# A change to a kernel

A Trainium2 kernel in raw Bass. Each change is traced through the code before it is run; then its result is given, and at the end why.

## The inputs

From the reference program:

~~~python
D_MODEL = 1024
BATCH = 1
SEQ = 512
DEPTH = 1
A_HEADS = 8
A_KV_HEADS = 2
A_HEAD_DIM = 64
WINDOW = 128
BLOCK = 128
N_BUCKETS = 32
MAX_DISTANCE = 128
B_HEADS = 4
B_KEY_DIM = 64
B_VAL_DIM = 128
B_RANK = 16
GATE_TAU = 16.0
CHUNK = 64
N_GROUPS = 4
EXPERTS_PER_GROUP = 8
TOP_K = 2
D_EXPERT = 256
EPS = 1e-6
NEG_INF = -1e30
IN_SPLITS = (
    A_HEADS * A_HEAD_DIM,
    A_KV_HEADS * A_HEAD_DIM,
    A_KV_HEADS * A_HEAD_DIM,
    B_HEADS * B_KEY_DIM,
    B_HEADS * B_KEY_DIM,
    B_HEADS * B_VAL_DIM,
    B_HEADS * B_VAL_DIM,
    B_RANK,
    D_MODEL,
    D_MODEL,
)
IN_WIDTH = sum(IN_SPLITS)
kernel_name = "hybrid_swa_gla_hier_moe_encoder"
_drawn_inputs = setup_inputs
def setup_inputs(seed: int = 0) -> dict:
    key = jax.random.key(seed)
    ks = jax.random.split(key, 22)
    f32 = jnp.float32
    def nrm(k, shape, scale):
        return jax.random.normal(k, shape, f32) * scale
    bk = B_HEADS * B_KEY_DIM
    return {
        "x": nrm(ks[0], (BATCH, SEQ, D_MODEL), 1.0),
        "w_in": nrm(ks[1], (DEPTH, D_MODEL, IN_WIDTH), D_MODEL ** -0.5),
        "rel_bias": nrm(ks[2], (N_BUCKETS, A_HEADS), 0.5),
        "attn_sink": nrm(ks[3], (DEPTH, A_HEADS), 0.5),
        "gla_wr_fwd": nrm(ks[4], (DEPTH, B_RANK, bk), B_RANK ** -0.5),
        "gla_br_fwd": nrm(ks[5], (DEPTH, bk), 0.1),
        "gla_wr_bwd": nrm(ks[6], (DEPTH, B_RANK, bk), B_RANK ** -0.5),
        "gla_br_bwd": nrm(ks[7], (DEPTH, bk), 0.1),
        "gla_norm": 1.0 + nrm(ks[8], (DEPTH, B_VAL_DIM), 0.01),
        "w_branch_a": nrm(ks[9], (DEPTH, A_HEADS * A_HEAD_DIM, D_MODEL), (A_HEADS * A_HEAD_DIM) ** -0.5),
        "w_branch_b": nrm(ks[10], (DEPTH, B_HEADS * B_VAL_DIM, D_MODEL), (B_HEADS * B_VAL_DIM) ** -0.5),
        "w_out": nrm(ks[11], (DEPTH, D_MODEL, D_MODEL), D_MODEL ** -0.5),
        "norm_mix": 1.0 + nrm(ks[12], (DEPTH, D_MODEL), 0.01),
        "norm_ffn": 1.0 + nrm(ks[13], (DEPTH, D_MODEL), 0.01),
        "router_group_w": nrm(ks[14], (DEPTH, D_MODEL, N_GROUPS), D_MODEL ** -0.5),
        "router_group_b": nrm(ks[15], (DEPTH, N_GROUPS), 0.01),
        "router_expert_w": nrm(ks[16], (DEPTH, D_MODEL, N_GROUPS * EXPERTS_PER_GROUP), D_MODEL ** -0.5),
        "router_expert_b": nrm(ks[17], (DEPTH, N_GROUPS * EXPERTS_PER_GROUP), 0.01),
        "expert_w_gate": nrm(ks[18], (DEPTH, N_GROUPS, EXPERTS_PER_GROUP, D_MODEL, D_EXPERT), D_MODEL ** -0.5),
        "expert_w_up": nrm(ks[19], (DEPTH, N_GROUPS, EXPERTS_PER_GROUP, D_MODEL, D_EXPERT), D_MODEL ** -0.5),
        "expert_w_down": nrm(ks[20], (DEPTH, N_GROUPS, EXPERTS_PER_GROUP, D_EXPERT, D_MODEL), D_EXPERT ** -0.5),
        "norm_final": 1.0 + nrm(ks[21], (D_MODEL,), 0.01),
    }
def setup_inputs(seed=0):
    import zlib
    import numpy as np
    out = dict(_drawn_inputs(seed))
    spreads = {}
    factors = {'attn_sink': 28.272,
     'gla_br_bwd': 2.861,
     'gla_norm': 17.917,
     'router_group_b': 44.267,
     'router_expert_b': 14.642,
     'norm_final': 30.056,
     'rel_bias': 2.855,
     'norm_ffn': 4.923}
    for name, (base, spread) in spreads.items():
        noise = np.random.default_rng([zlib.crc32(name.encode()), seed]).standard_normal(out[name].shape)
        drawn = base * np.exp(spread * noise) if base else spread * noise
        out[name] = __import__('jax').numpy.asarray(drawn.astype(out[name].dtype))
    for name, factor in factors.items():
        out[name] = (out[name] * factor).astype(out[name].dtype)
    return out
~~~

## The kernel

This version passes the check below. Parts that the changes do not touch are left out, as marked.

~~~python
import math
from contextlib import ExitStack
import numpy as np
import concourse.bass as bass
from concourse import mybir
F32 = mybir.dt.float32
F32R = mybir.dt.float32r
BF16 = mybir.dt.bfloat16
I32 = mybir.dt.int32
U32 = mybir.dt.uint32
ALU = mybir.AluOpType
ACT = mybir.ActivationFunctionType
AX = mybir.AxisListType.X
P = 128
SEQ = 512
D = 1024
NT = SEQ // P
KC = D // P
# ... lines 19 to 23 left out
GH, GK, GV, RANK = 4, 64, 128, 16
HALF = P // 2
TAU = 16.0
NG, NE = 4, 8
EXPERTS = NG * NE
FE = 256
# ... lines 30 to 35 left out
BG_AT = BV_AT + GH * GV
R_AT = BG_AT + GH * GV
NGRP = 4
GW = TOKW // NGRP
GATE_A, GATE_B = TOK0 + TOKW, TOK0 + TOKW + D
SLOTS = 64
PAIRS = EXPERTS // 2
LAST = PAIRS - 2
# ... lines 44 to 46 left out
CONST = {}
# ... lines 48 to 50 left out
    CONST[_name] = (_at, _at + _w)
    _at += _w
CONST_W = _at
IDENT = CONST["ident"][0]
# ... lines 55 to 89 left out
def hybrid_encoder(nc, x, w_in, rel_bias, attn_sink, wr_f, br_f, wr_b, br_b, gla_norm, w_a, w_b, w_out,
# ... lines 91 to 93 left out
    z_dram = nc.dram_tensor("expert_rows", (2 * SEQ, D), F32).ap()
    v_dram = nc.dram_tensor("bias_by_distance", (HEADS, 512), F32).ap()
    ctx = ExitStack()
    with ctx:
        def sb(name, shape, dt=F32):
            return ctx.enter_context(nc.sbuf_tensor(name, shape, dt))
        def sem(name):
            return ctx.enter_context(nc.semaphore(name))
        def place_at(at, name, width, dt=F32):
            with ExitStack() as gap:
# ... lines 104 to 112 stand in the diff
        gcol = sb("gcol", [P, KC])
        row_norms = sb("row_norms", [P, 6, NT])
        ss, rstd, ss2, rstd2, ss3, rstd3 = (row_norms[:, i_, :] for i_ in range(6))
        softmax = sb("softmax", [P, 4, 2])
        mx, nmx, den, esk = (softmax[:, i_, :] for i_ in range(4))
        dec = sb("dec", [P, GH, 2 * NT])
        between = sb("between", [P, GH, NT - 1])
        oss, ors = sb("oss", [P, NT, GH]), sb("ors", [P, NT, GH])
        half = sb("half", [P, GH])
        lg = sb("lg", [P, NT, NG + EXPERTS])
# ... lines 123 to 136 left out
        WSLOT = 2 * (3 * D * FE) // P
        PART = WSLOT // 6
        XH, XL = 0, KC * 512
        YA = XL + KC * 512
# ... lines 141 to 165 left out
        JOBW = KC * GW
# ... lines 167 to 191 left out
        MG = at_
        mg = v3(place_at(at_, "merged", KC * 512), 512)
        at_ += KC * 512
        YB = at_
# ... lines 196 to 225 left out
        turned_lg = place_at(YA + 2 * WSLOT + D, "turned_logits", SEQ)
        BOTH = HALF + NG + EXPERTS
        LT_BANK = {0: 0, 2: 2, 3: 4}
        both_halves = place_at(YA + 2 * WSLOT + D + SEQ, "both_halves", NG + EXPERTS)
        slot01 = place_at(YA, "slots01", 2 * WSLOT)
        slot2a, slot2b = place_at(MG, "slot2a", 2 * PART), place_at(RING2, "slot2b", 5 * PART)
        slot2c, slot2d = place_at(YA + 2 * WSLOT, "slot2c", PART), place_at(XL + 2 * D, "slot2d", PART)
        slot2e = place_at(2 * D, "slot2e", PART)
        assert YA + 2 * WSLOT + PART <= MG
        assert RING2 + 4 * PART >= END_ALL
# ... lines 236 to 245 stand in the diff
                      [(n_, 1), (n_, 2), (n_ + 1, 0)] if n_ + 1 < PAIRS else [(n_, 1), (n_, 2)])
# ... lines 247 to 258 stand in the diff
        xgT = v3(place_at(0, "xgT", D), P)
        y_sb = place_at(D, "y", D)[:, :]
        h_silu, h_sb = place_at(SMALL, "h_silu", FE)[:, :], place_at(SMALL + FE, "h_sb", FE)[:, :]
        hT = v3(place_at(SMALL + 2 * FE, "hT", 2 * P), P)
        zt = place_at(YA + WSLOT, "zt", NT * 2 * D)[:, :].rearrange("p (t w n) -> p t w n", t=NT, w=2)
        gfin = place_at(YA + WSLOT + NT * 2 * D, "gfin", D)[:, :]
        junk3 = place_at(YA + WSLOT + NT * 2 * D + D, "squares3", D)
        ylast = [[place_at(MG + (2 * i_ + j_) * D, f"ylast{i_}{j_}", D, F32R)[:, :] for j_ in range(2)] for i_ in range(2)]
        spare = YA + WSLOT + NT * 2 * D + 2 * D
        owner = v3(place_at(spare, "owner", 2 * SEQ, F32R), SEQ)
        two_rows = place_at(spare + 2 * SEQ, "two_rows", P // 2)[:, :]
        assert spare + 2 * SEQ + P // 2 <= YA + 2 * WSLOT
# ... lines 271 to 275 left out
        TABLE, WEIGHTS = slice(256, 384), slice(384, 512)
# ... lines 277 to 299 left out
        m_in = [[s[f"{m}{k}"] for m in ("gate_in", "up_in", "down_in")] for k in range(4)]
# ... lines 301 to 311 left out
        def job_view(w, J):
            n = {"q": 256, "k": P, "tok": GW}[jobs[J][0]]
            at = (J % 2) * JOBW
# ... lines 315 to 337 left out
        def unit_used(eng, u):
            kind, side, j = units[u]
            if kind == "gate":
                eng.wait_ge(s["gate_done"], KC * side + j + 1)
            elif kind == "branch":
# ... lines 343 to 353 stand in the diff
        block = ctx.enter_context(nc.Block())
        def key_blocks(b):
            return list(range(max(0, b - 1), min(NT, b + 2)))
# ... lines 357 to 359 left out
        TOK_HALVES = {i: k for k, i in enumerate(i for i in range(NI - 1) if i not in QUIET)}
        assert len(TOK_HALVES) == 6 * NT
# ... lines 362 to 364 left out
        FB, TB, SCB = (5, 6), (4, 0), (7, 1)
# ... lines 366 to 376 left out
        def _(sp):
            def small_loads():
                wr_v = wr[0:RANK, :].rearrange("r (h d k) -> r d h k", h=GH, d=2)
                br_v = wr[RANK:RANK + 1, :].rearrange("r (h d k) -> r d h k", h=GH, d=2)
                small = [(wr_v[:, 0], wr_f.rearrange("r (h k) -> r h k", h=GH)),
                         (wr_v[:, 1], wr_b.rearrange("r (h k) -> r h k", h=GH)),
# ... lines 383 to 389 stand in the diff
                         (rb[:, NG:], re_b.partition_broadcast(P))]
                for dst, src in small:
                    sp.dma_start(dst, src).then_inc(s["small_in"], 16)
            for t in range(NT):
                sp.dma_start(x_in[:, t, :], x[t * P:(t + 1) * P, :]).then_inc(s[f"rows_in{t}"], 16)
                if t == 0:
                    sp.dma_start(K["ident"], c_mat[:, IDENT:IDENT + P]).then_inc(s["ident_in"], 16)
            for k in range(2 * len(jobs)):
# ... lines 398 to 400 left out
                if k == RAWS:
# ... lines 402 to 404 left out
                    sp.dma_start(cst[:, IDENT + P:], c_mat[:, IDENT + P:]).then_inc(s["const_in"], 16)
                    sp.dma_start(cst[:, 0:IDENT], c_mat[:, 0:IDENT]).then_inc(s["const_in"], 16)
# ... lines 407 to 413 left out
                else:
                    at = K0 if what[0] == "k" else TOK0 + GW * what[1]
                    n = P if what[0] == "k" else GW
                    sp.dma_start(dst, w_rows[:, cs, at:at + n]).then_inc(raw1_in[k % RAWS], 16)
            def load_unit(u):
# ... lines 419 to 422 left out
                if kind == "gate":
                    at = (GATE_A, GATE_B)[side] + P * j
                    sp.dma_start(dst.rearrange("p (c n) -> p c n", c=KC), w_rows[:, :, at:at + P]).then_inc(to, 16)
# ... lines 426 to 431 left out
                        sp.dma_start(d4[kv * DH:(kv + 1) * DH, :, :], rows.rearrange("(g d) n -> d g n", d=DH)).then_inc(to, 16)
                else:
                    sp.dma_start(dst.rearrange("p (c n) -> p c n", c=4),
# ... lines 435 to 441 stand in the diff
                    for e in range(2):
                        sp.dma_start(ring[EXTRA[2 * m + e]], (g_rows, u_rows, d_rows)[m][:, bass.ds(2 * pair + e, 1), :].rearrange(
                            "p e n -> p (e n)")).then_inc(m_in[1][m], 16)
# ... lines 445 to 451 stand in the diff
            for u in range(2):
                load_unit(u)
            for i in range(ZERO_PIECES):
# ... lines 455 to 458 left out
            load_part(6)
# ... lines 460 to 462 left out
            sp.wait_ge(s["br_done"], KC)
            sp.dma_start(gffn, norm_ffn.partition_broadcast(P)).then_inc(s["gain_in"], 16)
            for u in range(FREE, len(units)):
# ... lines 466 to 481 stand in the diff
            sp.wait_ge(s["lo_done"], HALVES + len(units))
            load_part(18)
            store_rows(0)
# ... lines 485 to 487 left out
            for t in range(2, NT):
                load_part(16 + t - 2)
                store_rows(t)
            sp.wait_ge(s["rl_done"], 4)
            load_part(21)
            sp.wait_ge(s["rl_done"], 6)
            load_part(19)
# ... lines 495 to 500 stand in the diff
                sp.wait_ge(s["g_done"], h + 1)
                for e in range(2):
                    load_half(R + e, h)
            for q in range(R + 2, 6 * PAIRS):
                n, m, _ = order[q - R]
                used(m, n)
                load_part(q)
            sp.wait_ge(s["act_done"], 1)
            again = sp.value_load(acti[0:1, (ROUNDS - 1) * PAIRS:(ROUNDS - 1) * PAIRS + 1], min_val=0, max_val=1)
            with sp.If(again > 0):
                used(2, LAST - 1)
                done = sp.alloc_register("sp_pairs_done")
                sp.reg_mov(done, 0)
                with sp.Fori(0, ROUNDS - 1) as r:
                    with sp.Fori(0, PAIRS) as j:
                        act_ = sp.value_load(acti[0:1, bass.ds(PAIRS * r + j, 1)], min_val=0, max_val=1)
                        with sp.If(act_ > 0):
                            n = LAST + sp.snap(done, min_val=0, max_val=P)
                            load_extra(j, lambda m: used(m, n - 1))
                            sp.reg_add(done, done, 1)
            sp.wait_ge(s["moe_done"], 1)
            for t in range(NT):
                rows = z_dram[2 * P * t:2 * P * (t + 1), :].rearrange("(p w) n -> p w n", w=2)
                if t < 2:
                    sp.dma_start(zt[:, t], rows).then_inc(s[f"rows_in{t}"], 16)
                else:
                    rows = z_dram[2 * P * t:2 * P * (t + 1), :].rearrange("(i p) n -> p i n", i=2)
                    sp.dma_start(zt[:, t], rows).then_inc(s[f"rows_in{t}"], 16)
            sp.dma_start(gfin, norm_final.partition_broadcast(P)).then_inc(s["gain_in"], 16)
            for t in range(NT):
                sp.wait_ge(s["f_last"], t + 1)
                sp.dma_start(out[t * P:(t + 1) * P, :], x2[:, t, :]).then_inc(s["out_done"], 16)
            sp.wait_ge(s["out_done"], 16 * NT)
        @block.gpsimd
        def _(pool):
# ... lines 536 to 539 left out
            def inverse_root(dst, sums, n):
                nc.gpsimd.tensor_scalar(dst, sums, 1.0 / n, EPS, ALU.mult, ALU.add).then_inc(s["mean_done"], 1)
# ... lines 542 to 544 left out
            for t in range(NT):
                pool.wait_ge(s["ssA_done"], t + 1)
                inverse_root(rstd[:, t:t + 1], ss[:, t:t + 1], D).then_inc(s["rstd_done"], 1)
# ... lines 548 to 561 left out
            for b in range(NT):
                pool.wait_ge(s["o_sq"], b + 1)
                inverse_root(ors[:, b, :], oss[:, b, :], GV).then_inc(s["rstd_done"], 1)
            for t in range(NT):
                pool.wait_ge(s["ssA_done"], NT + t + 1)
                inverse_root(rstd2[:, t:t + 1], ss2[:, t:t + 1], D).then_inc(s["rstd_done"], 1)
# ... lines 568 to 598 left out
            for n in range(LAST):
                if n + 2 < PAIRS - 1:
                    gather(n + 2, n + 2, n % 2, True)
                else:
                    pool.wait_ge(s["dn_done"], 2 * (LAST - 1))
                    nc.gpsimd.memset(xg_last, 0.0).then_inc(s["xg_zero"], 1)
# ... lines 605 to 607 left out
            for k in range(2):
                pool.wait_ge(s[f"scattered{k}"], 16 * (LAST // 2))
            again = pool.value_load(acti[0:1, (ROUNDS - 1) * PAIRS:(ROUNDS - 1) * PAIRS + 1], min_val=0, max_val=1)
            with pool.If(again > 0):
# ... lines 612 to 615 left out
                with pool.Fori(0, ROUNDS - 1) as r:
                    with pool.Fori(0, PAIRS) as j:
                        act_ = pool.value_load(acti[0:1, bass.ds(PAIRS * r + j, 1)], min_val=0, max_val=1)
                        with pool.If(act_ > 0):
# ... lines 620 to 625 left out
                            pool.wait_ge(s["scattered1"], 16 * dv + 16 * (LAST // 2 + 1))
# ... lines 627 to 636 left out
        def _(pe):
# ... lines 638 to 642 left out
            def product(out_, stat, mov, first, last):
                for q_, (a_, b_) in enumerate(THREE):
                    ins_ = mm(out_, stat[a_], mov[b_], start=first and q_ == 0, stop=last and q_ == 2)
# ... lines 646 to 730 left out
            def gate_or_branch(u, cs=range(KC)):
# ... lines 732 to 737 left out
                if kind == "gate":
# ... lines 739 to 741 left out
                    for c in cs:
                        ws = [w[:, u % 2, c * P:(c + 1) * P] for w in (wh2, wl2)]
                        ins_ = product(bank[FB[j % 2]][:, :], ws, (xh[:, c, :], xl[:, c, :]), c == 0, c == KC - 1)
                    if KC - 1 in cs:
                        ins_.then_inc(s["gate_done"], 1)
                else:
# ... lines 748 to 750 left out
                    for o in (o for o in range(2) if 4 * o in cs):
                        pe.wait_ge(s["sig_done"], KC * side + 2 * j + o + 1)
                        for c in range(4):
                            ws = [w[:, u % 2, c * 256 + o * P:c * 256 + (o + 1) * P] for w in (wh2, wl2)]
                            ins_ = product(bank[FB[o]][:, :], ws, [y_[:, c, :] for y_ in ys], c == 0, c == 3)
                        ins_.then_inc(s["br_done"], 1)
            def turn_r():
                pe.wait_ge(s["mx_done"], NI)
                pe.wait_ge(s["tok_out"], NGRP * NT)
                for b in range(NT):
                    ins_ = tr(bank[0][0:RANK, b * P:(b + 1) * P], tok[:, b, R_AT:R_AT + RANK])
                ins_.then_inc(s["rt_done"], 1)
# ... lines 763 to 781 left out
            def whole_decay(b):
                pe.wait_ge(s["la_done"], NT + 2)
                for h in range(GH):
                    at = (h * NT + b) * 2
                    ins_ = mm(bank[TB[1]][:, at:at + 2], la[:, b, h * P:(h + 1) * P], K["ind"], start=True, stop=True)
                ins_.then_inc(s["dk_done"], 1)
# ... lines 788 to 830 left out
            def outputs(b):
# ... lines 832 to 839 left out
                for h in range(GH):
                    cols = slice(h * GV, (h + 1) * GV)
                    mm(o[:, cols], S_all[:, b, h * P:(h + 1) * P], tok[:, b, BV_AT + h * GV:BV_AT + (h + 1) * GV],
                       start=True, stop=False, skip_group_check=True)
                    ins = mm(o[:, cols], qdT[:, h, b * P:(b + 1) * P], st[:, b, cols], start=False, stop=True,
                             skip_group_check=True)
# ... lines 846 to 909 left out
            def route(t0, t1):
# ... lines 911 to 913 left out
                for c in range(KC):
                    at = (c % 2) * HALF
# ... lines 916 to 947 left out
            for u in range(NT):
                ins = mm(bank[4][0:1, P:P + EXPERTS], onesb[:, 0:1], selb[:, u, :], start=(u == 0), stop=(u == NT - 1),
                         skip_group_check=True)
# ... lines 951 to 953 left out
            for k in range(2 * NT):
                pe.wait_ge(s["hot_done"], k + 1)
                ins = mm(bank[3][:, TABLE][:, 0:PAIRS], hot[:, k, :], by_pair[:, k, :], start=(k == 0), stop=(k == 2 * NT - 1),
                         skip_group_check=True)
            ins.then_inc(s["first_done"], 1)
            keep_busy(17)
            def slot_weights():
                pe.wait_ge(s["hTs_done"], 1)
                pe.wait_ge(s["hot_done"], 2 * NT + 1)
                for k in range(2 * NT):
                    ins_ = mm(bank[3][:, WEIGHTS][:, 0:PAIRS], hot[:, k, :].bitcast(F32), by_weight[:, k, :], start=(k == 0),
                              stop=(k == 2 * NT - 1), skip_group_check=True)
                ins_.then_inc(s["ws_done"], 1)
            def later_tables():
                pe.wait_ge(s["hot_done"], 6 * NT + 1)
                for k in range(2 * NT):
                    ins_ = mm(bank[3][:, TABLE], hot2[:, k, :], tokens_at[:, k, :], start=(k == 0), stop=(k == 2 * NT - 1),
                              skip_group_check=True)
                ins_.then_inc(s["first_done"], 1)
                pe.wait_ge(s["hot_done"], 8 * NT + 1)
                for k in range(2 * NT):
                    ins_ = mm(bank[3][:, WEIGHTS], hot2[:, k, :].bitcast(F32), weights_at[:, k, :], start=(k == 0),
                              stop=(k == 2 * NT - 1), skip_group_check=True)
                ins_.then_inc(s["ws_done"], 1)
            def turn_x(n, k, loads):
                pe.wait_ge(s[f"gathered{k}"], 16 * loads)
                xv = xg[k].rearrange("p (q c) -> p c q", c=KC)
                for c in range(KC):
                    ins = tr(bank[c // 4][:, (c % 4) * P:(c % 4 + 1) * P], xv[:, c, :])
# ... lines 983 to 989 stand in the diff
                        pe.wait_ge(s["xgt_outA"], n + 1)
                    if m == 0 and c == KC // 2:
# ... lines 992 to 998 stand in the diff
                pe.wait_ge(s["h_done"], n + 1)
                hv = h_sb.rearrange("p (q j) -> p j q", j=2)
                for j in range(2):
# ... lines 1002 to 1008 stand in the diff
                pe.wait_ge(s["y_outD"], n + 1)
                for f in range(2):
# ... lines 1011 to 1017 stand in the diff
            turn_x(0, 0, 1)
            gate_or_up(0, 0, *weights_of(0), halved=True)
            for n in range(LAST):
                gate_or_up(n, 1, *weights_of(n))
                if n + 1 < LAST:
                    turn_x(n + 1, (n + 1) % 2, (n + 1) // 2 + 1)
                turn_h(n)
                if n + 1 < LAST:
# ... lines 1026 to 1047 left out
            def last_turn(i):
                k = (LAST + i) % 2
                pe.wait_ge(s[f"gathered{k}"], 16 * ((LAST + i) // 2 + 1))
                xv = (xg_in, xg_last)[i].rearrange("p (q c) -> p c q", c=KC)
                for c in range(KC):
                    ins = tr(bank[c // 4][:, (c % 4) * P:(c % 4 + 1) * P], xv[:, c, :])
                    if c % 4 == 3:
# ... lines 1055 to 1067 stand in the diff
                pe.wait_ge(s["lh_done"], i + 1)
                hv = h_sb.rearrange("p (q j) -> p j q", j=2)
                for j in range(2):
                    ins = tr(bank[3][:, j * P:(j + 1) * P], hv[:, j, :])
# ... lines 1072 to 1085 stand in the diff
                for q_ in range(2):
                    ins = mm(bank[at][:, :], owner[:, i, tt * P:(tt + 1) * P],
                             ylast[i][q_][:, f * 512:(f + 1) * 512], start=(first and q_ == 0), stop=(q_ == 1), skip_group_check=True)
                return ins
            def rows_to_tokens(tt, f, at):
                for h in range(2):
                    ins = mm(bank[at][h * P // 2:(h + 1) * P // 2, :], two_rows, zt[:, tt, h, f * 512:(f + 1) * 512],
                             start=False, stop=True, skip_group_check=True)
# ... lines 1094 to 1133 left out
        def _(act):
            A = nc.scalar.activation
# ... lines 1136 to 1148 left out
            def split_high(k):
                J = k // 2
# ... lines 1151 to 1155 left out
                for raw, h, _ in half_pieces(k):
                    ins_ = A(h, raw, ACT.Copy)
                ins_.then_inc(s["hi_done"], 1)
# ... lines 1159 to 1225 left out
            def rT_evac():
                act.wait_ge(s["rt_done"], 1)
                act.wait_ge(s["s_zero"], 4)
                for at in (0, 64):
                    A(rT[at:at + RANK, :], bank[0][0:RANK, :], ACT.Copy).then_inc(s["lr_hi"], 1)
            def wr_high():
                act.wait_ge(s["s_zero"], 1)
                for at in (0, 32):
                    A(wr3[at:at + RANK + 1, :], wr, ACT.Copy).then_inc(s["lr_hi"], 1)
# ... lines 1235 to 1284 left out
            def silu_gate():
                act.wait_ge(s["tok_out"], NGRP * NT)
                g_all = tok[:, :, BG_AT:BG_AT + GH * GV]
                A(g_all, g_all, ACT.Silu).then_inc(s["silu_done"], 1)
            def squares(b):
                act.wait_ge(s["o_done"], b + 1)
                for h in range(GH):
                    ins_ = A(la[:, b, h * GV:(h + 1) * GV], bank[TB[b % 2]][:, h * GV:(h + 1) * GV], ACT.Square,
                             accum_out=oss[:, b, h:h + 1])
                ins_.then_inc(s["o_sq"], 1)
# ... lines 1295 to 1333 left out
            def row_squares(t):
                act.wait_ge(s["x2_done"], 2 * (t + 1))
# ... lines 1336 to 1360 left out
            def silu(n):
                act.wait_ge(s["u2_done"], n + 1)
                A(h_silu, bank[2][:, 0:FE], ACT.Silu).then_inc(s["silu2_done"], 1)
            def y_evac(n, k, waits, weight):
                act.wait_ge(s["dn_done"], 2 * n + 1)
                if waits is not None:
# ... lines 1367 to 1396 left out
            def last_x(i):
                act.wait_ge(s["lx_done"], 2 * i + 1)
                A(xgT[:, 0:4, :], bank[0][:, :].rearrange("p (c n) -> p c n", c=4), ACT.Copy).then_inc(s["lx_out"], 1)
            def last_silu(i):
                act.wait_ge(s["lu_last"], i + 1)
                A(h_silu, bank[2][:, 0:FE], ACT.Silu).then_inc(s["lsilu_done"], 1)
# ... lines 1403 to 1413 left out
            for t in range(NT):
# ... lines 1415 to 1421 left out
                A(rstd3[:, t:t + 1], ss3[:, t:t + 1], ACT.Copy, scale=1.0 / D, bias=EPS).then_inc(s["ssA_done"], 1)
        @block.vector
        def _(dve):
# ... lines 1425 to 1434 left out
            def scaled(t):
                dve.wait_ge(s["rstd_done"], t + 1)
                V.tensor_scalar(x_in[:, t, :], x_in[:, t, :], rstd[:, t:t + 1], None, ALU.mult).then_inc(s["xn_done"], 1)
            for t in range(NT):
                scaled(t)
            def split_low(k):
                dve.wait_ge(s["hi_done"], k + 1)
                for raw, h, l in half_pieces(k):
                    ins_ = V.tensor_tensor(l, raw, h.bitcast(F32), ALU.subtract)
                ins_.then_inc(s["lo_done"], 1)
            split_low(0)
            dve.wait_ge(s["gcol_done"], 1)
            for c in range(KC):
# ... lines 1448 to 1450 left out
                V.scalar_tensor_tensor(out=xl[:, c, :], in0=bank[c][:, :], scalar=gcol[:, c:c + 1],
                                       in1=xh[:, c, :].bitcast(F32), op0=ALU.mult, op1=ALU.subtract).then_inc(s["xl_done"], 1)
# ... lines 1453 to 1480 left out
            V.tensor_copy(beforeb[:], K["before"]).then_inc(s["cb_done"], 1)
# ... lines 1482 to 1484 left out
            def maxima(i):
                b, h = items[i]
                kb = key_blocks(b)
                n, at = P * len(kb), P * (kb[0] - b + 1)
# ... lines 1489 to 1499 left out
                V.tensor_scalar(nmx[:, i % 2:i % 2 + 1], mx[:, i % 2:i % 2 + 1], -1.0, None, ALU.mult).then_inc(s["nmx_done"], 1)
            def normalise(i):
# ... lines 1502 to 1506 left out
                V.tensor_scalar(p_sb[:, j, 0:n], p_sb[:, j, 0:n], den[:, j:j + 1], None, ALU.mult).then_inc(s["norm_done"], 1)
# ... lines 1508 to 1511 left out
            def split_low_piece(k, part):
# ... lines 1513 to 1515 left out
                for raw, h, l in half_pieces(k):
                    ins_ = V.tensor_tensor(l[:, cs], raw[:, cs], h[:, cs].bitcast(F32), ALU.subtract)
                if part == 1:
                    ins_.then_inc(s["lo_done"], 1)
# ... lines 1520 to 1578 left out
            def u_evac(b):
# ... lines 1580 to 1582 left out
                for rows, n in ((slice(0, GK), b + 1), (slice(GK, P), b - 1)):
                    if 0 <= n < NT:
                        ins_ = V.tensor_tensor(st[rows, n, :].rearrange("p (h n) -> p h n", h=GH),
                                               bank[2 + b % 2][rows, :].rearrange("p (h n) -> p h n", h=GH),
                                               bc(between[rows, :, min(b, n)], GV), ALU.mult)
                ins_.then_inc(s["u_out"], 1)
                dve.wait_ge(s["u_out"], b + 1)
            def state_forward(k):
                for h in range(GH):
                    cols = slice(h * GV, (h + 1) * GV)
                    ins_ = V.scalar_tensor_tensor(out=st[0:GK, k + 1, cols], in0=st[0:GK, k, cols],
# ... lines 1594 to 1596 left out
            def state_backward(n):
                for h in range(GH):
                    cols = slice(h * GV, (h + 1) * GV)
                    ins_ = V.scalar_tensor_tensor(out=st[GK:P, n - 1, cols], in0=st[GK:P, n, cols],
                                                  scalar=between[GK:P, h, n - 1:n], in1=st[GK:P, n - 1, cols],
                                                  op0=ALU.mult, op1=ALU.add)
                link(ins_)
                if n == 1:
                    dve.sem_inc(s["st_done"], 1)
            def gate_weights():
# ... lines 1607 to 1613 stand in the diff
            def normed_gla(b):
                dve.wait_ge(s["rstd_done"], NT + b + 1)
                if b >= 2:
                    dve.wait_ge(s["yt_done"], b - 1)
                for h in range(GH):
                    cols = slice(h * GV, (h + 1) * GV)
                    ins_ = V.scalar_tensor_tensor(out=e12[:, b % 2, cols], in0=bank[TB[b % 2]][:, cols],
                                                  scalar=ors[:, b, h:h + 1], in1=tok[:, b, BG_AT + h * GV:BG_AT + (h + 1) * GV],
                                                  op0=ALU.mult, op1=ALU.mult)
                ins_.then_inc(s["yt_in"], 1)
# ... lines 1624 to 1627 left out
            def merge(side, jj):
                for j in (2 * jj, 2 * jj + 1):
# ... lines 1630 to 1633 left out
                    V.tensor_tensor(gated, gated, bank[FB[j % 2]][:, :], ALU.mult).then_inc(s["mul_done"], 1)
# ... lines 1635 to 1675 left out
            def residual(t):
                if t == 0:
                    dve.wait_ge(s["res_in"], 16 * NT)
                for n in range(2):
                    k = 2 * t + n
                    dve.wait_ge(s["wo_done"], k + 1)
                    cols = slice(n * 512, (n + 1) * 512)
                    V.tensor_tensor(x2[:, t, cols] if t < NT - 1 else bank[k][:, :], x2[:, t, cols], bank[k][:, :], ALU.add
                                    ).then_inc(s["x2_done"], 1)
            def normed(t):
# ... lines 1686 to 1688 left out
                V.scalar_tensor_tensor(out=hn_st[:, t, :], in0=rows_of(t), scalar=rstd2[:, t:t + 1], in1=gffn,
                                       op0=ALU.mult, op1=ALU.mult).then_inc(s["hn_done"], 1)
# ... lines 1691 to 1744 left out
            V.tensor_tensor(shifted, g_lg, bc(gmax, NG), ALU.subtract).then_inc(s["rexp_in"], 1)
# ... lines 1746 to 1796 left out
            def later_tables():
                later = slice(PAIRS, P)
# ... lines 1799 to 1805 left out
                for k in range(2 * NT):
                    V.tensor_scalar(tokens_at[:, k, :], K["iota"], pf[:, 1, k:k + 1], K["tokval"][:, k:k + 1],
                                    ALU.is_equal, ALU.mult).then_inc(s["hot_done"], 1)
                dve.wait_ge(s["first_done"], 2)
                V.tensor_scalar(ztab[:, later], bank[3][:, TABLE][:, later], float(NOWHERE), None, ALU.add).then_inc(s["tabs_done"], 1)
                dve.wait_ge(s["tabs_done"], 2)
                V.tensor_scalar(gtab[:, later], ztab[:, later], 1, None, ALU.logical_shift_right).then_inc(s["tabs_done"], 1)
                for k in range(2 * NT):
                    V.tensor_scalar(weights_at[:, k, :], K["iota"], pf[:, 1, k:k + 1],
                                    wts[:, k // NT, k % NT:k % NT + 1], ALU.is_equal, ALU.mult).then_inc(s["hot_done"], 1)
                dve.wait_ge(s["ws_done"], 2)
                V.tensor_copy(wtab[:, later], bank[3][:, WEIGHTS][:, later]).then_inc(s["ws_out"], 1)
# ... lines 1818 to 1821 left out
            def hidden(n):
                dve.wait_ge(s["silu2_done"], n + 1)
                V.tensor_tensor(h_sb, h_silu, bank[2][:, FE:2 * FE], ALU.mult).then_inc(s["h_done"], 1)
# ... lines 1825 to 1827 left out
            def y_evac(n, k, waits, weight):
                dve.wait_ge(s["dn_done"], 2 * n + 2)
                if waits is not None:
                    dve.wait_ge(s[f"scattered{k}"], 16 * waits)
                V.tensor_scalar(y_sb[:, 512:1024], bank[5][:, :], weight, None, ALU.mult).then_inc(s["y_outD"], 1)
# ... lines 1833 to 1853 left out
            V.tensor_tensor(by_weight, by_weight, bc(wts[:].rearrange("p w t -> p (w t)"), PAIRS), ALU.mult).then_inc(s["hot_done"], 1)
# ... lines 1855 to 1884 left out
            def last_x(i):
                dve.wait_ge(s["lx_done"], 2 * i + 2)
# ... lines 1887 to 1891 left out
            def last_hidden(i):
                dve.wait_ge(s["lsilu_done"], i + 1)
                V.tensor_tensor(h_sb, h_silu, bank[2][:, FE:2 * FE], ALU.mult).then_inc(s["lh_done"], 1)
# ... lines 1895 to 1897 left out
            def last_low(i, f):
                dve.wait_ge(s["ly_hi"], 2 * i + f + 1)
                cols = slice(f * 512, (f + 1) * 512)
                V.scalar_tensor_tensor(out=ylast[i][1][:, cols], in0=bank[4 + f][:, :], scalar=wtab[:, LAST + i:LAST + i + 1],
                                       in1=ylast[i][0][:, cols].bitcast(F32), op0=ALU.mult, op1=ALU.subtract).then_inc(s["ly_lo"], 1)
            def accumulate(n, t, f, at):
                cols = slice(f * 512, (f + 1) * 512)
                dve.wait_ge(s["comb_done"], n)
                V.tensor_tensor(x2[:, t, cols], x2[:, t, cols], bank[at][:, :], ALU.add).then_inc(s["f_acc"], 1)
# ... lines 1907 to 1933 left out
            def final_norm(t):
                dve.wait_ge(s["rstd_done"], 3 * NT + t + 1)
                V.scalar_tensor_tensor(out=x2[:, t, :], in0=rows_of(t), scalar=rstd3[:, t:t + 1], in1=gfin,
                                       op0=ALU.mult, op1=ALU.mult).then_inc(s["f_last"], 1)
# ... lines 1938 to 1970 left out
~~~

## The check

Each version is built for the chip and then run in the instruction-level simulator with its race detector on. The run must end, and the outputs must be finite and agree with the reference within bounds. A version can fail by a data race, a semaphore race, a deadlock, NaN or inf, wrong values, a read of memory that it has not written, or a refusal by the build. The simulator fills memory that was never written with NaN and refuses most reads of bytes that still belong to an earlier tile.

## Change 1, to the kernel above

~~~diff
--- before.py
+++ after.py
@@ -104,9 +104,11 @@
                 if at:
                     gap.enter_context(nc.sbuf_tensor(f"below_{name}", [P, at], F32))
                 return gap.enter_context(nc.sbuf_tensor(name, [P, width], dt))
-        rw = sb("rw", [P, KC, NG + EXPERTS])
-        gn = sb("gn", [P, GV])
-        cst = sb("cst", [P, CONST_W])
+        GN_AT = KC * (NG + EXPERTS)
+        CST_AT = GN_AT + GV
+        fixed = sb("fixed", [P, CST_AT + CONST_W])
+        rw = fixed[:, 0:GN_AT].rearrange("p (c n) -> p c n", c=KC)
+        gn, cst = fixed[:, GN_AT:CST_AT], fixed[:, CST_AT:]
         K = {n: cst[:, a:b] for n, (a, b) in CONST.items()}
         rb = sb("rb", [P, NG + EXPERTS])
         sink = sb("sink", [P, HEADS])
@@ -236,10 +238,12 @@
         nil_rows = place_at(RING2 + 4 * PART, "nil_rows", D)[:, :]
         part0, part1 = ([slot01[:, (k_ + i_) * PART:(k_ + i_ + 1) * PART] for i_ in range(6)] for k_ in (0, 6))
         behind = [slot2b[:, i_ * PART:(i_ + 1) * PART] for i_ in range(5)]
-        ring = (part0 + [behind[4], behind[3]] + part1 + [slot2a[:, i_ * PART:(i_ + 1) * PART] for i_ in range(2)]
-                + behind[0:3] + [slot2c[:, :], slot2d[:, :], slot2e[:, :]])
+        split = (fixed[:, 0:PART // 2], place_at(YB + 3 * D, "slot2f", PART // 2)[:, :])
+        assert PART // 2 <= CST_AT + CONST["before"][1] and PART // 2 <= CST_AT + IDENT and PART // 2 == D
+        ring = (part0 + [behind[4]] + part1 + [slot2a[:, i_ * PART:(i_ + 1) * PART] for i_ in range(2)]
+                + [behind[3]] + behind[0:3] + [slot2c[:, :], slot2d[:, :], slot2e[:, :], split])
         R = len(ring)
-        EXTRA = (8, 9, 10, 11, 16, 17)
+        EXTRA = (7, 8, 9, 10, 4, 5)
         turns = [(0, 0)]
         for n_ in range(PAIRS):
             turns += ([(n_, 1), (n_ + 1, 0), (n_, 2)] if n_ + 1 < LAST else
@@ -247,12 +251,13 @@
         order = [(n_, m_, e_) for n_, m_ in turns for e_ in range(2)]
         place_of = {w_: i_ % R for i_, w_ in enumerate(order)}
         at_the_end = {place_of[w_] for w_ in order[6 * LAST:]}
-        assert len(place_of) == 6 * PAIRS and not at_the_end & (set(EXTRA) | set(range(8, 16)))
+        assert len(place_of) == 6 * PAIRS and not at_the_end & (set(EXTRA) | set(range(7, 15)))
         assert all(n_ >= LAST for n_, _, _ in order[6 * LAST:])
         HALVED = range(R, R + 2)
         ZERO_PIECES = 2 * NT
-        arrived = {(n_, m_): sum(32 if q_ in HALVED else 16 for q_, (p_, w_, _) in enumerate(order)
+        arrived = {(n_, m_): sum(32 if q_ in HALVED or ring[q_ % R] is split else 16 for q_, (p_, w_, _) in enumerate(order)
                                  if w_ == m_ and p_ % 4 == n_ % 4 and p_ <= n_) for n_ in range(PAIRS) for m_ in range(3)}
+        assert all(arrived[LAST - 1, m_] == 128 for m_ in range(3)) and (LAST - 1) % 4 == 1
         xg_in, xg_extra, xg_last = (place_at(a_, n_, D)[:, :] for a_, n_ in
                                     ((XL + D, "xg"), (MG, "xg_extra"), (YA + WSLOT + NT * 2 * D + D, "xg_last")))
         xg = [xg_in, xg_in, xg_extra]
@@ -343,11 +348,13 @@
                 eng.wait_ge(s["br_done"], KC * side + 2 * j + 2)
             else:
                 eng.wait_ge(s["out_used"], j + 1)
-        def slot_views(n):
-            own = [ring[EXTRA[i] if n is None else place_of[n, i // 2, i % 2]] for i in range(6)]
-            gu = [[own[2 * m + e].rearrange("p (c n) -> p c n", c=KC) for e in range(2)] for m in range(2)]
-            dn = [own[4 + e].rearrange("p (j n) -> p j n", j=2) for e in range(2)]
-            return gu, dn
+        def weights(n, m, e, a, b):
+            at = ring[EXTRA[2 * m + e] if n is None else place_of[n, m, e]]
+            if at is not split:
+                return at[:, a:b]
+            return at[a // D][:, a % D:a % D + b - a]
+        def down_rows(n, e, j, f):
+            return weights(n, 2, e, j * D + f * 512, j * D + (f + 1) * 512)
         g_rows = e_gate.rearrange("e (p c) n -> p e (c n)", p=P)
         u_rows = e_up.rearrange("e (p c) n -> p e (c n)", p=P)
         d_rows = e_down.rearrange("e (p j) n -> p e (j n)", p=P)
@@ -383,7 +390,7 @@
                          (br_v[:, 0], br_f.rearrange("(a h k) -> a h k", a=1, h=GH)),
                          (br_v[:, 1], br_b.rearrange("(a h k) -> a h k", a=1, h=GH)),
                          (sink[:], attn_sink.partition_broadcast(P)),
-                         (gn[:], gla_norm.partition_broadcast(P)),
+                         (gn, gla_norm.partition_broadcast(P)),
                          (rw[:, :, 0:NG], rg_w.rearrange("(c p) n -> p c n", p=P)),
                          (rw[:, :, NG:], re_w.rearrange("(c p) n -> p c n", p=P)),
                          (rb[:, 0:NG], rg_b.partition_broadcast(P)),
@@ -435,7 +442,11 @@
                                  w_b.rearrange("(k p) n -> p k n", p=P)[:, :, 256 * j:256 * (j + 1)]).then_inc(to, 16)
             def load_part(q):
                 pair, m, e = order[q]
-                sp.dma_start(ring[q % R], (g_rows, u_rows, d_rows)[m][:, 2 * pair + e, :]).then_inc(m_in[pair % 4][m], 16)
+                if ring[q % R] is split:
+                    load_half(q, 0)
+                    load_half(q, 1)
+                else:
+                    sp.dma_start(ring[q % R], (g_rows, u_rows, d_rows)[m][:, 2 * pair + e, :]).then_inc(m_in[pair % 4][m], 16)
             def load_extra(pair, waits):
                 for m in range(3):
                     waits(m)
@@ -445,7 +456,7 @@
             def load_half(q, h):
                 pair, m, e = order[q]
                 cols = slice(h * PART // 2, (h + 1) * PART // 2)
-                sp.dma_start(ring[q % R][:, cols], (g_rows, u_rows, d_rows)[m][:, 2 * pair + e, cols]).then_inc(m_in[pair % 4][m], 16)
+                sp.dma_start(split[h] if ring[q % R] is split else ring[q % R][:, cols], (g_rows, u_rows, d_rows)[m][:, 2 * pair + e, cols]).then_inc(m_in[pair % 4][m], 16)
             sp.wait_ge(s["lo_done"], 2 * len(jobs))
             sp.wait_ge(s["xg_zero"], 1)
             FREE = 18
@@ -466,16 +477,16 @@
                 load_unit(u)
                 k = u - FREE
                 if k < 12:
-                    load_part(k if k < 6 else 2 + k)
+                    load_part(k if k < 6 else 1 + k)
                 if k == 8:
                     sp.wait_ge(s["br_done"], 2 * KC)
                 if k >= 12:
                     sp.wait_ge(s["ml_done"], KC)
-                    load_part(2 + k)
+                    load_part(1 + k)
                 if 8 <= k < 8 + NT:
                     sp.dma_start(x2[:, k - 8, :], x[(k - 8) * P:(k - 7) * P, :]).then_inc(s["res_in"], 16)
             sp.wait_ge(s["merged"], KC)
-            load_part(7)
+            load_part(15)
             def store_rows(t):
                 sp.wait_ge(s["hn_done"], t + 1)
                 sp.dma_start(hn_dram[t * P:(t + 1) * P, :], hn_st[:, t, :]).then_inc(s["hn_out"], 16)
@@ -495,6 +506,8 @@
             sp.wait_ge(s["hn_out"], 16 * (ZERO_PIECES + NT))
             sp.wait_ge(s["hT_done"], 2 * NT)
             load_part(20)
+            sp.wait_ge(s["x2_done"], 2 * NT)
+            load_part(22)
             def used(m, n):
                 sp.wait_ge(s[("g_done", "u2_done", "dn_done")[m]], (n + 2, n + 1, 2 * (n + 1))[m])
             for h in range(2):
@@ -983,7 +996,6 @@
                     if c % 4 == 3:
                         ins.then_inc(s["xt_done"], 1)
             def gate_or_up(n, m, own, k, loads, halved=False):
-                gu, _ = slot_views(own)
                 pe.wait_ge(m_in[k][m], loads(m))
                 for c in range(KC):
                     if m == 0 and c == 0:
@@ -992,7 +1004,7 @@
                         pe.wait_ge(s["xgt_outD"], n + 1)
                     for e in range(2):
                         ins = mm(bank[2][e * SLOTS:(e + 1) * SLOTS, m * FE:(m + 1) * FE], xgT[:, c, e * SLOTS:(e + 1) * SLOTS],
-                                 gu[m][e][:, c], start=(c == 0), stop=(c == KC - 1), skip_group_check=True)
+                                 weights(own, m, e, c * FE, (c + 1) * FE), start=(c == 0), stop=(c == KC - 1), skip_group_check=True)
                     if c == KC - 1 or (halved and c == KC // 2 - 1):
                         ins.then_inc(s[("g_done", "u2_done")[m]], 1)
             def turn_h(n):
@@ -1002,7 +1014,6 @@
                     ins = tr(bank[3][:, j * P:(j + 1) * P], hv[:, j, :])
                 ins.then_inc(s["ht_done"], 1)
             def down(n, own, k, loads):
-                _, dn = slot_views(own)
                 pe.wait_ge(s["hTs_done"], n + 1)
                 pe.wait_ge(m_in[k][2], loads(2))
                 pe.wait_ge(s["y_outA"], n + 1)
@@ -1011,7 +1022,7 @@
                     for j in range(2):
                         for e in range(2):
                             ins = mm(bank[4 + f][e * SLOTS:(e + 1) * SLOTS, :], hT[:, j, e * SLOTS:(e + 1) * SLOTS],
-                                     dn[e][:, j, f * 512:(f + 1) * 512], start=(j == 0), stop=(j == 1), skip_group_check=True)
+                                     down_rows(own, e, j, f), start=(j == 0), stop=(j == 1), skip_group_check=True)
                     ins.then_inc(s["dn_done"], 1)
             def weights_of(n):
                 return n, n % 4, lambda m: arrived[n, m]
@@ -1055,13 +1066,12 @@
                         ins.then_inc(s["lx_done"], 1)
             def last_gate_up(i, m):
                 own, k, loads = weights_of(LAST + i)
-                gu, _ = slot_views(own)
                 pe.wait_ge(s["lx_out"], 2 * (i + 1))
                 pe.wait_ge(m_in[k][m], loads(m))
                 for c in range(KC):
                     for e in range(2):
                         ins = mm(bank[2][e * SLOTS:(e + 1) * SLOTS, m * FE:(m + 1) * FE], xgT[:, c, e * SLOTS:(e + 1) * SLOTS],
-                                 gu[m][e][:, c], start=(c == 0), stop=(c == KC - 1), skip_group_check=True)
+                                 weights(own, m, e, c * FE, (c + 1) * FE), start=(c == 0), stop=(c == KC - 1), skip_group_check=True)
                 if m == 1:
                     ins.then_inc(s["lu_last"], 1)
             def last_turn_h(i):
@@ -1072,14 +1082,13 @@
                 ins.then_inc(s["lht_done"], 1)
             def last_down(i):
                 own, k, loads = weights_of(LAST + i)
-                _, dn = slot_views(own)
                 pe.wait_ge(s["lhT_done"], i + 1)
                 pe.wait_ge(m_in[k][2], loads(2))
                 for f in range(2):
                     for j in range(2):
                         for e in range(2):
                             ins = mm(bank[4 + f][e * SLOTS:(e + 1) * SLOTS, :], hT[:, j, e * SLOTS:(e + 1) * SLOTS],
-                                     dn[e][:, j, f * 512:(f + 1) * 512], start=(j == 0), stop=(j == 1), skip_group_check=True)
+                                     down_rows(own, e, j, f), start=(j == 0), stop=(j == 1), skip_group_check=True)
                     ins.then_inc(s["ldn_done"], 1)
             def to_tokens(i, f, tt, at, first):
                 pe.wait_ge(s["ly_lo"], 2 * i + f + 1)
@@ -1607,7 +1616,7 @@
                 dve.wait_ge(s["silu_done"], 1)
                 for b in range(NT):
                     g_all = tok[:, b, BG_AT:BG_AT + GH * GV].rearrange("p (h n) -> p h n", h=GH)
-                    ins_ = V.tensor_tensor(g_all, g_all, gn[:].unsqueeze(1).to_broadcast([P, GH, GV]), ALU.mult)
+                    ins_ = V.tensor_tensor(g_all, g_all, gn.unsqueeze(1).to_broadcast([P, GH, GV]), ALU.mult)
                 link(ins_)
                 V.tensor_tensor(both_halves[:, :], K["ident"][:, 0:NG + EXPERTS], K["ident"][:, HALF:BOTH], ALU.add
                                 ).then_inc(s["cb_done"], 1)
~~~

### Trace

1. Hunks in order.
- `fixed` replaces the tiles `rw`, `gn` and `cst` with one tile and three views.
- `ring` is reordered: `behind[3]` moves from place 7 to place 15, and a two-piece `split` becomes the last place. Its pieces are `fixed[:, 0:1024]` and `slot2f` at `YB + 3 * D`. `EXTRA` changes.
- The `at_the_end` assertion, the `arrived` counts and a new 128 assertion change.
- `weights` and `down_rows` replace `slot_views`.
- `gn[:]` becomes `gn` in the small load and in `gate_weights`.
- `load_part` and `load_half` handle `split`.
- The SP queue's early loads are renumbered, and `load_part(22)` is added after `x2_done`.
- The PE matmuls take the new views.

2. Sizes. WSLOT = 2*(3*1024*256)//128 = 12288, so PART = 2048 and PART//2 = 1024 = D. GN_AT = 8*36 = 288 and CST_AT = 416. The first piece of `split` covers `rw`, `gn` and constant columns 0..607. The assertion demands that `before` ends at or after column 608 and that IDENT is at least 608. The table of constants is left out. These asserts hold only if it is laid out so, and nothing printed contradicts that.

3. Places. The new ring is 0-5 part0, 6 behind[4], 7-12 part1, 13-14 slot2a, 15 behind[3], 16-18 behind[0:3], 19 slot2c, 20 slot2d, 21 slot2e, 22 split, so R = 23. The old ring had R = 22 with part1 at 8-13.

4. First loads. `load_part(6)` goes to behind[4] as before. k = 0..5 loads 0..5, k = 6..11 loads 7..12, and k = 12, 13 after `ml_done` loads 13, 14 (slot2a). `load_part(15)` after `merged` fills behind[3], which was the old 7. Then come 18, 16, 17, 21, 19, 20 and the new 22. Every q from 0 to 22 is loaded once, and each physical slot keeps its earlier gate. This closes.

5. Order of weights. Turn 0 is (0,0). Turns 1+3n, 2+3n, 3+3n are (n,1), (n+1,0), (n,2) for n up to 12. Then 40 is (13,1), 41 (13,2), 42 (14,0), 43 (14,1), 44 (14,2), 45 (15,0), 46 (15,1), 47 (15,2). Part q is turn q//2, e = q%2.

6. Halved loads are q = 23, (4,0,1), into place 0, and q = 24, (3,2,0), into place 1. Each half waits for `g_done` h+1, and `gate_or_up(0, 0, ..., halved=True)` increments after c = 3 and after c = 7, so columns 0..1023 and 1024..2047 are free in that order. Then q = 25 waits on order[2] = (0,1), which is the use it replaces. This closes.

7. Split parts are q = 22 (4,0,0), q = 45 (7,1,1), q = 68 (11,1,0) and q = 91 (15,0,1). Each adds 32 to its count through two `load_half` calls, and `arrived` adds 32 for them. Pairs 1, 5, 9, 13 hold neither a split nor a halved part, so arrived[13, m] = 4*2*16 = 128, and the assertion holds. In `weights`, a gate slice c*256 with a // 1024 = 0 or 1 never crosses a piece, and a down slice j*1024 + f*512 stays inside one piece. This closes.

8. Is `fixed` free when part 22 lands? `gn` is read in `gate_weights`, well before the residual. `K["before"]` is copied to `beforeb` ahead of the vector queue's residual, but the reads of `rw` are in left-out lines. SP has also waited for `hT_done` 8 and `rl_done` 6. The last reads of `yb` and `rw` are not printed, so no fault is claimed.

9. The end. Order[84:] lies at places 84-69 = 15..22 and then 0..3. `EXTRA` = 7, 8, 9, 10, 4, 5 and range(7, 15) are disjoint from these, so the assertion passes. Places 4 and 5 were last filled by q = 73 and 74, turns 36 (11,2) and 37 (12,1). `load_extra` first waits for all uses up to LAST-1 = 13. This closes.

10. But other buffers lie on top of part1, and renumbering changes which part last sits in each of its slots. `xg_last` is at `YA + WSLOT + NT*2*D + D`, offset 8192 + 1024 = 9216 in part1's half of `slot01`. 9216 = 4*2048 + 1024, so it is columns 1024..2047 of part1[4]. Its writer is printed on the Pool queue, at n = 13, where n + 2 = 15 is not below 15: `pool.wait_ge(s["dn_done"], 2 * (LAST - 1))`, then `nc.gpsimd.memset(xg_last, 0.0)`. The wait is `dn_done` 26, after both halves of down(12).

11. Which part is last in part1[4]? Before the change it was place 12 with R = 22: q = 12, 34, 56, 78. q = 78 is turn 39, (12,2), exactly what `dn_done` 26 covers. Now it is place 11 with R = 23: q = 11, 34, 57, 80. q = 80 is turn 40, (13,1,0): the up weights of pair 13, expert e = 0. SP loads it after order[57] = turn 28 (9,1) by `used(1, 9)`, so it is resident early.

12. Does anything put the memset after the read? The PE loop at n = 13 begins with `gate_or_up(n, 1, *weights_of(n))`; the ring order (n,1), (n+1,0), (n,2) puts down(12) before it. So `dn_done` reaches 26 before up(13) completes. That matmul reads `weights(13, 1, 0, c*256, ...)`, columns 1024..2047 for c = 4..7, the memset's bytes. Its completion is shown by `u2_done` 14, for which the Pool does not wait in the printed branch. The gather of pair 14 can depend at most on the turn of pair 13, issued before up(13), and a scatter of pair 12 depends on down(12). Nothing printed orders the Pool write with the PE read. The Trainium skill's architecture page says engines run in parallel and synchronise only through semaphores.

13. Could the assertion have caught it? It compares `range(7, 15)` only with the places of pairs 14 and 15; pair 13 is not in that set, so the build passes over it. `zt`, `gfin`, `owner` and `two_rows` fill part1 after later waits, mostly unprinted: place 12 holds q = 81, (13,1,1), under `owner`, whose writer is left out.

14. Weighing. The space changes, counts and slices close. The fault is the zeroing of `xg_last` while the up weights of pair 13 in place 11 may still be read. The missing order is there on every schedule, so the race detector should report it. Wrong values would follow only if the memset really won. Unseen lines could still hold a wait, but only before the memset's own iteration. The forecast is a data race.

Verdict before the run: it fails with a data race (chance of passing: 8 in 100).

### Result

The version failed with a semaphore race.

~~~text
SemaphoreRace: SP (I-355) increments semaphore 218:down_in1 from 96 to 112 and is not ordered after PE (I-3605)'s wait for it >= 96, which can be met by SP (I-310) (incremented it to 80), SP (I-312) (incremented it to 96) and also by SP (I-312) (incremented it to 96) and this update: on hardware the wait may pass after either.
~~~

## Trying a fix

The message says SP I-355 takes `down_in1` from 96 to 112 unordered with PE I-3605's wait for 96. `arrived[9, 2]` is 96, the wait in down(9); the increment is part q = 82, (13,2,0). With R = 23 it waits for `order[59]`, (10,0,1). Gate(10) precedes down(9), so `g_done` does not cover that wait; R = 22 gave `order[60]`, (9,2). Parts 88 and 94 repeat the slip. SP can wait for the counted arrivals; doing it in `load_part` covers all three. Steps 10 to 12 found a further fault, `xg_last` over place 11. Interchanging the last two pairs of part1 places returns `part1[4]` and `part1[5]` to parts 78 and 79, also under `owner`; load order and `EXTRA` follow.

~~~diff
--- before.py
+++ after.py
@@ -241,8 +241,8 @@
         split = (fixed[:, 0:PART // 2], place_at(YB + 3 * D, "slot2f", PART // 2)[:, :])
         assert PART // 2 <= CST_AT + CONST["before"][1] and PART // 2 <= CST_AT + IDENT and PART // 2 == D
-        ring = (part0 + [behind[4]] + part1 + [slot2a[:, i_ * PART:(i_ + 1) * PART] for i_ in range(2)]
+        ring = (part0 + [behind[4]] + part1[0:2] + part1[4:6] + part1[2:4] + [slot2a[:, i_ * PART:(i_ + 1) * PART] for i_ in range(2)]
                 + [behind[3]] + behind[0:3] + [slot2c[:, :], slot2d[:, :], slot2e[:, :], split])
         R = len(ring)
-        EXTRA = (7, 8, 9, 10, 4, 5)
+        EXTRA = (7, 8, 11, 12, 4, 5)
         turns = [(0, 0)]
         for n_ in range(PAIRS):
@@ -443,4 +443,6 @@
             def load_part(q):
                 pair, m, e = order[q]
+                if pair >= 4 and e == 0:
+                    sp.wait_ge(m_in[pair % 4][m], arrived[pair - 4, m])
                 if ring[q % R] is split:
                     load_half(q, 0)
@@ -478,5 +480,5 @@
                 k = u - FREE
                 if k < 12:
-                    load_part(k if k < 6 else 1 + k)
+                    load_part(k if k < 6 else (7, 8, 11, 12, 9, 10)[k - 6])
                 if k == 8:
                     sp.wait_ge(s["br_done"], 2 * KC)
~~~

Each first part of a pair from 4 on is now issued after the increments that the previous wait on its semaphore counted, all from loads issued earlier, so no cycle arises. The memset's `dn_done` 26 again covers the last part under `xg_last`. Each part1 slot keeps its early gate, and the extra pairs keep `part1[0]` to `part1[3]`. The risk left is an unprinted reader of `fixed` or an unprinted tile over a renumbered slot. Chance of passing: 80 in 100.

The patched version passed the check.

The run confirms that the patched version passes; it was not run on a chip. The patch cures the reported order. Elsewhere the new waits mostly repeat order that `used` already gave, and no part of the change is given up. The swap of part1 places was not tested alone, nor was the wait before part 22.

## Why change 1 failed

Settled from the tools' source: an increment that a wait for at least a count did not count is safe when it is ordered after the wait, or after the increments that the wait counted. With R = 22 the slot's own wait gave the first order, because it was for a down use. The patched version supplies the second.

A chip could be harmed (not run): the Trainium skill's DMA page says a later DMA's early engine increments can fill a shared count before the earlier DMA has fully landed.

The trace in hindsight. Step 7 went wrong in its "This closes": "arrived[13, m] = 4*2*16 = 128, and the assertion holds" is true, but it does not settle the semaphores. It checked totals, never that each increment for pair n is ordered after the PE's wait for pair n-4 on the same semaphore, or after what that wait counts. Step 5 had the needed list of turns. Step 14's "The space changes, counts and slices close" repeats the omission: the totals are right and the patched version keeps them, but the order of the increments did not close.

The fault of steps 10 to 12 was not what the message reported. Its arithmetic recounts: q = 80, (13,1,0), lies under `xg_last`, and the printed wait is `dn_done` 26. No run shows it, since the check stopped at the other fault. The patched version does not have it: `part1[4]` is now place 9, whose last part is q = 78, (12,2,0), which `dn_done` 26 covers.

To carry over. When a ring of loads changes length, recompute for each load, the irregular last turns included, which use its slot wait covers, and check that this use comes after the previous consumer's wait on the semaphore the load increments, or that the load is ordered after the increments which that wait counts.
